# A change to a kernel

A Trainium2 kernel in raw Bass. Each change is traced through the code before it is run; then its result is given, and at the end why.

## The inputs

From the reference program:

~~~python
D_MODEL = 1024
BATCH = 1
SEQ = 256
DEPTH = 1
MEM_LEN = 256
EPS = 1e-6
DA_HEADS = 4
DA_QK_DIM = 64
DA_V_DIM = 2 * DA_QK_DIM
DA_WIDTH = DA_HEADS * DA_V_DIM
QK_WIDTH = DA_HEADS * 2 * DA_QK_DIM
POOL_WINDOWS = (2, 4, 8, 16)
POOL_GROUPS = len(POOL_WINDOWS)
POOL_WIDTH = D_MODEL - DA_WIDTH
POOL_GROUP_DIM = POOL_WIDTH // POOL_GROUPS
MIX_WIDTH = DA_WIDTH + POOL_WIDTH
IN_WIDTH = 2 * QK_WIDTH + DA_WIDTH + POOL_WIDTH
ROPE_THETA = 500000.0
ROPE_DIM = DA_QK_DIM // 4
BLOCK_Q = 128
X_HEADS = 4
X_HEAD_DIM = D_MODEL // X_HEADS
D_FF = -(-(8 * D_MODEL) // (3 * 256)) * 256
DEPTH_2 = 2
RET_HEADS = 4
RET_DK = 128
RET_DV = 128
RET_CHUNK = 128
ROPE_BASE = 10000.0
NSA_HEADS = 8
NSA_KV_GROUPS = 2
NSA_HPG = NSA_HEADS // NSA_KV_GROUPS
NSA_HD = 64
CMP_BLOCK = 32
CMP_STRIDE = 16
SLC_BLOCK = 64
N_SELECT = 8
FORCED_LOCAL = 2
FORCE_BONUS = 1.0e4
WINDOW = 512
Q_BLOCK = 128
HGRN_HEADS = 8
HGRN_DK = D_MODEL // HGRN_HEADS
HGRN_DV = D_MODEL // HGRN_HEADS
HGRN_CHUNK = 64
def setup_inputs(seed=0):
    out = dict(first_inputs(seed))
    for name, value in second_inputs(seed + 1).items():
        if name != "x":
            out[name + "_2"] = value
    return out
def setup_inputs(seed=0):
    import zlib
    import numpy as np
    out = dict(_drawn_inputs(seed))
    spreads = {}
    factors = {'lambda_k1': 2.851,
     'lambda_q2': 3.004,
     'g_subln': 4.361,
     'g_mix_post': 3.166,
     'g_x_pre': 3.662,
     'g_x_post': 11.748,
     'g_ffn_pre': 9.649,
     'g_ffn_post': 20.283,
     'cmp_pos_k_2': 33.501,
     'cmp_w1_k_2': 3.064,
     'cmp_w2_k_2': 2.983,
     'cmp_pos_v_2': 18.45,
     'hgrn_norm_g_2': 67.453,
     'norm_mix_g_2': 2.974,
     'norm_ffn_g_2': 7.033}
    for name, (base, spread) in spreads.items():
        noise = np.random.default_rng([zlib.crc32(name.encode()), seed]).standard_normal(out[name].shape)
        drawn = base * np.exp(spread * noise) if base else spread * noise
        out[name] = __import__('jax').numpy.asarray(drawn.astype(out[name].dtype))
    for name, factor in factors.items():
        out[name] = (out[name] * factor).astype(out[name].dtype)
    return out
~~~

## The kernel

This version passes the check below. Parts that the changes do not touch are left out, as marked.

~~~python
import math
from contextlib import ExitStack
import numpy as np
import concourse.bass as bass
from concourse import mybir
ALU = mybir.AluOpType
ACT = mybir.ActivationFunctionType
AX = mybir.AxisListType.X
F32 = mybir.dt.float32
F32R = mybir.dt.float32r
I32 = mybir.dt.int32
P = 128
D = 1024
S = 256
NT = S // P
KT = D // P
# ... lines 17 to 22 left out
RING = 4
# ... lines 24 to 27 left out
LEVELS = (1, 2, 4, 8, 16, 32, 64)
# ... lines 29 to 33 left out
BASE = {}
# ... lines 35 to 43 left out
PAIRS = {"out": (2, 3, 0, 1), "xo": (0, 1, 2, 3), "eo": (2, 3, 0, 1), "oo": (0, 1, 2, 3)}
N_OF = dict(PHASES, out=4)
LATE_UNIT = {5: BASE["kv5"], 6: BASE["kv6"], 7: BASE["kv6"] + 1}
# ... lines 47 to 60 left out
CONST = {}
# ... lines 62 to 68 left out
GAIN = {}
# ... lines 70 to 76 left out
def bank_reads(u):
    n = [0, 0]
    at = 0
# ... lines 80 to 85 left out
def build(nc, stream, x_in, mem_in, pos_in, gains_in, rows_in, consts_in, poolm_in, wpool_in, retm_in,
# ... lines 87 to 89 left out
    def sem(name):
        if name not in sems:
            sems[name] = ctx.enter_context(nc.semaphore(name))
        return sems[name]
    def sb(stack, name, shape, dt=F32):
        return stack.enter_context(nc.sbuf_tensor("s_" + name, shape, dt))
    with ctx:
# ... lines 97 to 124 left out
        memTh = sb(a_, "memTh", [P, KT, S], F32R)
        memTl = sb(a_, "memTl", [P, KT, S], F32R)
# ... lines 127 to 132 left out
        un = sb(a2, "un", [P, NT, 512])
# ... lines 134 to 144 left out
        px = sb(a3, "px", [P, 2, 2, S])
        pxT = sb(a3, "pxT", [P, 2, 2, S])
# ... lines 147 to 153 stand in the diff
        hb = sb(f_, "hb", [P, 2, 512])
        f_.close()
# ... lines 156 to 174 left out
        on = sb(b_, "on", [P, NT * 4, P])
# ... lines 176 to 185 left out
        nh = sb(b4, "nh", [P, 4, S], F32R)
        nl = sb(b4, "nl", [P, 4, S], F32R)
# ... lines 188 to 191 left out
        c_ = ExitStack()
        qd = sb(c_, "qd", [P, 8, S])
        kd = sb(c_, "kd", [P, 8, S])
        fT = sb(c_, "fT", [P, 8 * S])
        tot = sb(c_, "tot", [P, 8 * S // 2 + 8 * S // 4])
# ... lines 197 to 203 stand in the diff
        DD = ctx.enter_context(nc.psum_tensor("D", [P, 4, 512], F32))
        G, TB = [GT[:, i, :] for i in range(2)], [GT[:, 2 + i, :] for i in range(2)]
        DB = [DD[:, i, :] for i in range(4)]
        hi_ready, lo_ready, unit_done = sem("hi_ready"), sem("lo_ready"), sem("unit_done")
# ... lines 208 to 215 left out
        def same_rows(ap, n):
            return ap.rearrange("p (a b) -> p a b", a=1).broadcast_to([ap.shape[0], n, ap.shape[-1]])
        def second_blocks(ap, s):
            return ap.rearrange("p (b two s) -> p b two s", two=2, s=s)[:, :, 1, :]
# ... lines 220 to 227 left out
        def sum_banks(ph):
            return [banks[k] for k in SUMS[ph]]
        def norm_banks(n):
            if n == 2:
                return [DB[2], DB[3], TB[0], TB[1]]
            ph = {3: "xo", 4: "dn0", 5: "eo", 6: "dn1", 7: "oo"}.get(n)
            return DB if ph is None else [b for k, b in banks.items() if k not in SUMS[ph]]
        def late_kv_bank(j):
            return {5: TB[0], 6: DB[0], 7: DB[1]}[j]
        def wait_sum(eng, ph, c):
            if c < 3:
                eng.wait_ge(sem("sum_done"), 3 * list(SUMS).index(ph) + c + 1)
            else:
                eng.wait_ge(unit_done, sum_at(ph, N_OF[ph] - 1) + 1)
# ... lines 242 to 252 left out
        def _(sp):
# ... lines 254 to 262 left out
            with sp.Fori(1, N_UNITS // RING) as i:
                for j in range(RING):
                    sp.wait_ge(lo_ready, i * RING + (j - RING + 1))
                    sp.dma_start(raw[:, j, :], stream[bass.ds(i * RING + j, 1), :, :]
                                 .rearrange("a p n -> p (a n)")).then_inc(landed[j], 16)
            for u in range(N_UNITS // RING * RING, N_UNITS):
                sp.wait_ge(lo_ready, u - RING + 1)
# ... lines 270 to 276 left out
        def _(pool):
            pool.wait_ge(sem("cst_first_in"), 16)
            def power(name):
                c, n = POW_COL[name], POW_N.get(name, 1)
                pool.wait_ge(ms_ready, pow_at(name) + 1)
                nc.gpsimd.tensor_tensor(rstd[:, c], ms[:, c], const("half")[:, 0:n],
                                        ALU.pow).then_inc(rstd_ready, 1)
            def load_row(r, version):
                pool.wait_ge(sem("x_part"), 4 * version)
# ... lines 286 to 296 stand in the diff
            pool.dma_start(gb[:], rows_in[0, :].partition_broadcast(P)).then_inc(sem("gb_in"), 16)
            power("mem.0")
# ... lines 299 to 327 left out
            pool.dma_start(hgm[:], hgm_in).then_inc(sem("hgm_in"), 16)
            nc.gpsimd.memset(at[:], 0.0).then_inc(sem("at_zero"), 1)
# ... lines 330 to 336 left out
        def _(act):
            def split(u, i=None):
                if u >= N_UNITS:
                    return
                k = 0 if i is None else i
                act.wait_ge(landed[u % RING], k * 16 + 16 * (u // RING + (u % RING > 0)))
                if u >= RING:
                    act.wait_ge(unit_done, k * RING + (u - RING + 1))
                n = KT * NG_COLS if u == NG_UNIT else UNIT
                nc.scalar.activation(whi[:, u % RING, 0:n], raw[:, u % RING, 0:n], ACT.Copy)\
                    .then_inc(hi_ready, 1)
# ... lines 348 to 371 left out
            def evac_rows(u, dst, col, func=ACT.Copy):
                act.wait_ge(unit_done, u + 1)
# ... lines 374 to 377 left out
            def evac(u, dst, func=ACT.Copy, scale=1.0):
                act.wait_ge(unit_done, u + 1)
                nc.scalar.activation(dst, halves(G[bank(u)][:]), func, scale=scale)\
                    .then_inc(bank_read[bank(u)], 1)
            def rope_raw(j, u, buf, which):
                act.wait_ge(unit_done, u + 1)
# ... lines 384 to 390 left out
            def post_squares(ph):
                for c in range(4):
                    wait_sum(act, ph, c)
# ... lines 394 to 402 left out
            def mlp(f):
                u0, p0 = BASE[f"gu{f}"], f * (GU // 2)
                def pair(q, i=None):
# ... lines 406 to 411 left out
                    dst = hTh[:, 2 * q:2 * q + 2, :] if i is None else hTh[:, bass.ds(i * 4 + 2 * q, 2), :]
                    nc.scalar.activation(dst, halves(hb[:, q % 2, :]), ACT.Copy).then_inc(sem("h_hi"), 1)
# ... lines 414 to 425 left out
            for i in range(4):
                norm_hi(0, xTh, (2 * i, 2 * i + 1))
                act.wait_ge(sem(f"first_in{i}"), 16)
                nc.scalar.activation(whi[:, 0, 512 * i:512 * i + 512], raw[:, 0, 512 * i:512 * i + 512],
                                     ACT.Copy).then_inc(sem("first_hi") if i < 3 else hi_ready, 1)
# ... lines 431 to 433 left out
            def evac_scaled(u, dst):
                act.wait_ge(unit_done, u + 1)
                act.wait_ge(rstd_ready, pow_at("x0.1") + 1)
                for t in range(NT):
                    ins = nc.scalar.activation(dst[:, t, :], halves(G[bank(u)][:])[:, t, :], ACT.Copy,
                                               scale=rstd[:, POW_COL[f"x0.{t}"]])
                ins.then_inc(bank_read[bank(u)], 1)
            evac_scaled(u0, vn[:, :, 0:256])
# ... lines 442 to 453 stand in the diff
            rope_raw(0, u0 + 4, qraw, "_a")
            split(u0 + 4 + RING)
            rope_raw(1, u0 + 5, qraw, "_a")
            split(u0 + 5 + RING)
            norm_hi(1, memTh)
# ... lines 459 to 481 left out
            kv0 = BASE["kv"]
            def kv_evac(j):
                if j < 4:
                    evac(kv0 + j, kxT[:, 2 * j:2 * j + 2, :])
                else:
                    evac(kv0 + j, vx[:, :, 256 * (j - 4):256 * (j - 3)])
            def late_kv_evac(j):
                act.wait_ge(unit_done, LATE_UNIT[j] + 1)
                nc.scalar.activation(vx[:, :, 256 * (j - 4):256 * (j - 3)], halves(late_kv_bank(j)[:]), ACT.Copy)\
                    .then_inc(sem("kv_late"), 1)
            kv_evac(0)
            split(kv0 + RING)
            exps(0)
            exps(1)
            for h in range(4):
                kv_evac(h + 1)
                for s in (2 * h, 2 * h + 1):
                    act.wait_ge(sem("da_tr"), s + 1)
                    if s >= 2:
                        act.wait_ge(sem("da_out"), s - 1)
# ... lines 502 to 506 left out
                split(kv0 + 1 + h + RING)
            act.wait_ge(sem("da_nat"), 8)
            nc.scalar.activation(sm[:].rearrange("p a b n -> p (a b n)"), un[:].rearrange("p t n -> p (t n)"),
# ... lines 510 to 520 stand in the diff
            split(sum_at("out", 2) + RING)
            late_kv_evac(6)
            norm_hi(2, xTh)
            split(sum_at("out", 3) + RING)
            split(LATE_UNIT[6] + RING)
            late_kv_evac(7)
            split(LATE_UNIT[7] + RING)
            u0 = BASE["xq"]
            def x_exp(h):
# ... lines 530 to 535 left out
                ins.then_inc(sem("x_exp"), 1)
# ... lines 537 to 550 left out
            x_exp(0)
# ... lines 552 to 590 left out
            act.wait_ge(unit_done, u0 + 6)
# ... lines 592 to 618 left out
            def n_hi(hp):
                act.wait_ge(sem("n_out"), 2 * hp + 2)
                nc.scalar.activation(nh[:, hp, :], n_out_bank(hp), ACT.Copy)\
                    .then_inc(sem("n_hi"), 1)
            def pcT_half(b):
                act.wait_ge(sem("cmp_tr"), b + 1)
                nc.scalar.activation(pcT[0:NCMP, 4 * b:4 * b + 4, :],
                                     DB[2][0:NCMP, :].rearrange("p (k n) -> p k n", k=4), ACT.Copy)\
                    .then_inc(sem("pcT"), 1)
# ... lines 628 to 632 left out
                    .then_inc(sem("npT_a"), 1)
            for s in range(4):
# ... lines 635 to 644 stand in the diff
                    if h < 2:
                        pcT_half(2 + h)
# ... lines 647 to 652 left out
                    elif h < 4:
# ... lines 654 to 660 left out
            nc.scalar.activation(osq, on[:], ACT.Square).then_inc(sem("gn_sq"), 1)
            split(u0 + 13 + RING)
            split(BASE["eo"] + RING)
            for hp in range(2):
                act.wait_ge(sem("ret_T"), hp + 1)
                nc.scalar.activation(xTh[:, 2 * hp:2 * hp + 2, :], halves(DB[hp][:]), ACT.Copy)\
                    .then_inc(sem("ret_hi"), 1)
            split(BASE["eo"] + 1 + RING)
            norm(5, BASE["eo"] + 3, 3)
# ... lines 670 to 673 left out
            for j in range(4):
                split(u0 + j + RING)
                act.wait_ge(bank_read[j % 2], bank_reads(u0 + j + 1)[j % 2])
                nc.scalar.activation(qd[:, 2 * j:2 * j + 2, :], qd[:, 2 * j:2 * j + 2, :], ACT.Silu)\
# ... lines 678 to 713 left out
        def _(dve):
# ... lines 715 to 719 left out
            def split(u, i=None):
                if u >= N_UNITS:
                    return
                k = 0 if i is None else i
                dve.wait_ge(hi_ready, k * RING + (u + 1))
                n = KT * NG_COLS if u == NG_UNIT else UNIT
                nc.vector.tensor_tensor(wlo[:, u % RING, 0:n], raw[:, u % RING, 0:n],
                                        whi[:, u % RING, 0:n], ALU.subtract).then_inc(lo_ready, 1)
# ... lines 728 to 761 left out
            def evac_scaled(u, dst):
                r, n, _ = dst.shape
                dve.wait_ge(unit_done, u + 1)
                nc.vector.tensor_tensor(dst, G[bank(u)][0:r, 0:S * n].rearrange("p (a n) -> p a n", n=S),
                                        same_rows(rb[0:r, :], n), ALU.mult)\
                    .then_inc(bank_read[bank(u)], 1)
# ... lines 768 to 809 left out
            def add_sum(ph, late=None):
                for c in range(4):
                    wait_sum(dve, ph, c)
# ... lines 813 to 824 left out
            def mlp(f):
# ... lines 826 to 828 left out
                def pair(q, i=None):
                    k = 0 if i is None else i
                    gate, up = gate_up_banks(q)
                    dve.wait_ge(unit_done, k * 4 + (u0 + 2 * q + 1))
# ... lines 833 to 839 left out
                    dve.wait_ge(unit_done, k * 4 + (u0 + 2 * q + 2))
# ... lines 841 to 849 left out
                    at_ = slice(2 * q, 2 * q + 2) if i is None else bass.ds(i * 4 + 2 * q, 2)
# ... lines 851 to 869 left out
            for i in range(4):
# ... lines 871 to 873 left out
                else:
                    dve.wait_ge(hi_ready, 1)
                c = slice(512 * i, 512 * i + 512)
                nc.vector.tensor_tensor(wlo[:, 0, c], raw[:, 0, c], whi[:, 0, c], ALU.subtract)\
                    .then_inc(sem("first_lo") if i < 3 else lo_ready, 1)
# ... lines 879 to 884 stand in the diff
            c1, c2 = 201 / 32, 2029 / 2 ** 20
            c3 = two_pi - c1 - c2
# ... lines 887 to 890 left out
            def angle(out_, shift, turn):
# ... lines 892 to 896 left out
                link(nc.vector.scalar_tensor_tensor(out_[:], turns, -c3, out_[:], ALU.mult, ALU.add))
                link(nc.vector.tensor_scalar(out_[:], out_[:], shift, 3.1415925, ALU.add, ALU.min))
# ... lines 899 to 905 stand in the diff
            for j in range(2):
                split(u0 + 2 + j + RING)
# ... lines 908 to 923 left out
            for j in range(4):
# ... lines 925 to 935 left out
                if j == 1:
                    norm_lo(1, memTh, memTl)
# ... lines 938 to 945 left out
                    dve.wait_ge(sem("da_tr"), s - 1)
# ... lines 947 to 954 left out
            kv0 = BASE["kv"]
# ... lines 956 to 964 left out
                    .then_inc(sem("da_probs"), 1)
            def da_copy(s):
# ... lines 967 to 975 stand in the diff
                if h >= 1:
                    da_copy(2 * h - 2)
                    da_copy(2 * h - 1)
                if h < 3:
                    maxes(2 * h + 2)
                    maxes(2 * h + 3)
                    probs(2 * h + 2)
                    probs(2 * h + 3)
                split(kv0 + 1 + h + RING)
            da_copy(6)
            da_copy(7)
            dve.wait_ge(sem("da_sq"), 1)
            heads = un[:].rearrange("p t (h n) -> p (t h) n", n=P)
# ... lines 989 to 994 left out
            nc.vector.tensor_tensor(heads, heads, same_cols(rstd[:, k], P), ALU.mult)\
                .then_inc(sem("da_normed"), 1)
# ... lines 997 to 1002 left out
            split(LATE_UNIT[5] + RING)
# ... lines 1004 to 1011 left out
            split(LATE_UNIT[6] + RING)
            split(LATE_UNIT[7] + RING)
# ... lines 1014 to 1019 left out
            def x_probs(h):
                b = h % 2
                dve.wait_ge(sem("x_exp"), h + 1)
# ... lines 1023 to 1027 left out
            def x_lo(h):
                dve.wait_ge(sem("x_hi"), h + 1)
                nc.vector.tensor_tensor(xTl[:, 2 * h:2 * h + 2, :], halves(DB[2 + h % 2][:]),
                                        xTh[:, 2 * h:2 * h + 2, :], ALU.subtract).then_inc(sem("x_lo"), 1)
# ... lines 1032 to 1210 left out
            nc.vector.tensor_tensor(on[:], on[:], same_cols(rstd[:, k], P), ALU.mult)\
                .then_inc(sem("ret_normed"), 1)
# ... lines 1213 to 1239 left out
            def merge(idx, hg):
                dve.wait_ge(sem("hg_prod"), 2 * idx + hg + 1)
                q4, k4 = qd[:, 4 * hg:4 * hg + 4, :], kd[:, 4 * hg:4 * hg + 4, :]
                if idx == 0:
                    nc.vector.tensor_tensor(q4, q4, fT[:, 1024 * hg:1024 * hg + 1024]
# ... lines 1245 to 1247 left out
                s = LEVELS[idx - 1]
                nb = 1024 // (2 * s)
                tt = t_of[s][:, hg * 2 * nb:(hg + 1) * 2 * nb].rearrange("p (b two) -> p b two", two=2)
                qv = q4.rearrange("p h n -> p (h n)").rearrange("p (b two s) -> p b two s", two=2, s=s)
                kv = k4.rearrange("p h n -> p (h n)").rearrange("p (b two s) -> p b two s", two=2, s=s)
                nc.vector.tensor_tensor(qv[:, :, 1, :], qv[:, :, 1, :],
                                        tt[:, :, 0:1].broadcast_to([P, nb, s]), ALU.mult)
                if s < 64:
                    nc.vector.tensor_tensor(t_of[2 * s][:, hg * nb:(hg + 1) * nb], tt[:, :, 0], tt[:, :, 1],
                                            ALU.mult)
                nc.vector.tensor_tensor(kv[:, :, 0, :], kv[:, :, 0, :],
                                        tt[:, :, 1:2].broadcast_to([P, nb, s]), ALU.mult)\
# ... lines 1260 to 1283 stand in the diff
                    if idx < 8:
                        merge(idx, hg)
                    keep(idx, hg)
                if idx < 6:
                    split(u0 + 8 + idx + RING)
# ... lines 1289 to 1295 left out
            def hg_gated(b):
                t, hh = b % 2, 4 * (b // 2)
                dve.wait_ge(sem("hg_sq"), b + 1)
                ins = nc.vector.reduce_sum(
                    ss[:, 4 * b:4 * b + 4], kd[:, 2 * b:2 * b + 2, :].rearrange("p a (c n) -> p (a c) n", n=P),
                    AX)
                if t == 1:
                    link(ins)
                    mean_square(f"hg{b // 2}", ss[:, 4 * b - 4:4 * b + 4], P)
# ... lines 1305 to 1308 left out
            def hg_scaled(half):
                k = POW_COL[f"hg{half}"]
                dve.wait_ge(rstd_ready, pow_at(f"hg{half}") + 1)
                dve.wait_ge(sem("hg_gated"), 2 * half + 2)
                for t in range(NT):
                    o = oh[:, t, 4 * half:4 * half + 4, :]
# ... lines 1315 to 1343 left out
        def _(pe):
# ... lines 1345 to 1349 left out
            def wait_unit(u, i=None):
                k = 0 if i is None else i
                pe.wait_ge(lo_ready, k * RING + (u + 1))
            def wait_bank(u):
                n = bank_reads(u)[bank(u)]
                if n > 0:
                    pe.wait_ge(bank_read[bank(u)], n)
            def columns(u, act_h, act_l, ready=None):
                hi = whi[:, u % RING, :].rearrange("p (k n) -> p k n", k=KT)
                lo = wlo[:, u % RING, :].rearrange("p (k n) -> p k n", k=KT)
                for f in range(2):
                    for kt in range(KT):
                        if ready is not None and f == 0:
                            pe.wait_ge(ready[0], ready[1] + max(kt + 1, 2))
                        c = slice(P * f, P * f + P)
                        ins = passes(G[bank(u)][:, S * f:S * f + S], (hi[:, kt, c], lo[:, kt, c]),
                                     (act_h[:, kt, :], act_l[:, kt, :]), kt == 0, kt == KT - 1)
                return ins
            def wide_columns(u, o):
                hi = whi[:, u % RING, :].rearrange("p (k n) -> p k n", k=KT)
                lo = wlo[:, u % RING, :].rearrange("p (k n) -> p k n", k=KT)
                c = [slice(P * f, P * f + P) for f in range(2)]
# ... lines 1372 to 1382 left out
            def values_and_gates(u):
                n, c = 256 + NG_COLS, UNIT * (u % RING)
# ... lines 1385 to 1402 stand in the diff
                        c = slice(P * t, P * t + P)
                        ins = passes((G[bank(u)] if o is None else o)[:, 256 * t:256 * t + 256], (act_h[:, kt, c], act_l[:, kt, c]),
                                     (hi[:, kt, :], lo[:, kt, :]), kt == 0, kt == KT - 1)
                return ins
            def unit(u, kind, act_h=None, act_l=None, **kw):
                act_h = xTh if act_h is None else act_h
                act_l = xTl if act_l is None else act_l
# ... lines 1410 to 1418 stand in the diff
            def raw_transposes():
                pe.wait_ge(sem("cst_first_in"), 16)
# ... lines 1421 to 1427 left out
            def first_unit():
# ... lines 1429 to 1432 left out
                for i in range(5):
                    if i < 4:
# ... lines 1435 to 1437 left out
                        else:
                            pe.wait_ge(hi_ready, 1)
# ... lines 1440 to 1442 left out
                    if i >= 1:
# ... lines 1444 to 1446 left out
                        else:
                            pe.wait_ge(lo_ready, 1)
# ... lines 1449 to 1452 left out
                ins.then_inc(unit_done, 1)
            def second_unit(u):
                hi, lo = (w[:, u % RING, :].rearrange("p (k n) -> p k n", k=KT) for w in (whi, wlo))
                o = G[bank(u)]
                pe.wait_ge(hi_ready, u + 1)
# ... lines 1458 to 1469 left out
                ins.then_inc(unit_done, 1)
# ... lines 1471 to 1494 left out
            def first_wide(u, o, n):
                hi, lo = (w[:, u % RING, :].rearrange("p (k n) -> p k n", k=KT) for w in (whi, wlo))
                wait_unit(u)
                for kt in range(KT):
                    pe.wait_ge(sem("norm_hi"), KT * n + kt + 1)
                    for f in range(2):
                        c = slice(P * f, P * f + P)
# ... lines 1502 to 1510 left out
                ins.then_inc(unit_done, 1)
            def first_columns(u, n):
# ... lines 1513 to 1515 left out
                for kt in range(KT):
                    pe.wait_ge(sem("xT_ready"), KT * n + max(kt + 1, 2))
                    for f in range(2):
                        c = slice(P * f, P * f + P)
                        ins = passes(G[bank(u)][:, S * f:S * f + S], (hi[:, kt, c], lo[:, kt, c]),
                                     (xTh[:, kt, :], xTl[:, kt, :]), kt == f == 0, kt == KT - 1 and f == 1)
                ins.then_inc(unit_done, 1)
            def rb_spread(n):
                name = NORMS[n][1]
                pe.wait_ge(rstd_ready, pow_at(name + ".1") + 1)
                for t in range(NT):
# ... lines 1527 to 1533 stand in the diff
                wait_unit(u)
                hi = whi[:, u % RING, :].rearrange("p (k n) -> p k n", k=2)
                lo = wlo[:, u % RING, :].rearrange("p (k n) -> p k n", k=2)
                if first is None:
                    first = 2 * (PAIRS[ph][j] if ph in PAIRS else j)
                for b, o in enumerate(sum_banks(ph)):
# ... lines 1540 to 1545 stand in the diff
                    for kk in range(2):
                        ins = passes(o[:], (act_h[:, first + kk, c], act_l[:, first + kk, c]),
                                     (hi[:, kk, w], lo[:, kk, w]), j == 0 and kk == 0, j == last and kk == 1)
                    if j == last and b < 3:
                        ins.then_inc(sem("sum_done"), 1)
                ins.then_inc(unit_done, 1)
            def mlp(f):
                u0, p0, n = BASE[f"gu{f}"], f * (GU // 2), [3, 5, 7][f]
                def pair(q, i=None):
                    k = 0 if i is None else i
                    for c, read in ((0, "gate_read"), (1, "up_sum")):
                        u = u0 + 2 * q + c
                        if i is None and q == 0 and c == 0:
# ... lines 1559 to 1562 left out
                        if i is None and q == 1 and c == 1:
                            pe.wait_ge(sem("rb_ready"), 2 * f + 1)
                        if i is not None or p0 + q >= 2:
                            pe.wait_ge(sem(read), k * 2 + (p0 + q - 1))
                        wide_columns(u, gate_up_banks(q)[c]).then_inc(unit_done, 1)
# ... lines 1568 to 1605 left out
            for g in range(4):
                c = slice(P * g, P * g + P)
                o = halves(DB[g // 2][:])[:, g % 2, :]
                nc.tensor.matmul(o[:, 0:P], un[:, 0, c], poolm[:, g, 0:P], start=True, stop=True)
                nc.tensor.matmul(o[:, P:S], un[:, 0, c], poolm[:, g, P:2 * P], start=True, stop=False)
                ins = nc.tensor.matmul(o[:, P:S], un[:, 1, c], poolm[:, g, 2 * P:], start=False, stop=True)
# ... lines 1612 to 1621 left out
            unit(BASE["kv"], columns, memTh, memTl)
            def da_scores(s):
# ... lines 1624 to 1632 left out
                for m in range(2):
                    r = slice(64 * m, 64 * m + 64)
                    ins = nc.tensor.matmul(DB[2 * t + m][:, 0:kend], qT[r, h, P * t:P * t + P],
                                           kT[r, h, 0:kend], start=True, stop=True)
                ins.then_inc(sem("da_scores"), 1)
# ... lines 1638 to 1651 stand in the diff
                ins.then_inc(sem("da_out"), 1)
            kv0 = BASE["kv"]
            da_scores(0)
            da_scores(1)
            for h in range(4):
                unit(kv0 + h + 1, columns if h < 3 else rows, memTh, memTl)
# ... lines 1658 to 1666 left out
            sum_unit("out", 0, late=True)
            da_out(6)
            da_out(7)
            def head_transposes(src, waits, signal, pairs, first=0):
                pe.wait_ge(*waits)
                for hp in range(first, first + pairs):
                    for h in (2 * hp, 2 * hp + 1):
                        for t in range(NT):
                            ins = nc.tensor.transpose(DB[hp][:, S * (h % 2) + P * t:S * (h % 2) + P * t + P],
                                                      src(t, h), ident)
# ... lines 1677 to 1684 stand in the diff
            late_kv(6)
            norm_transposes(2)
            late_kv(7)
            u0 = BASE["xq"]
            def x_scores(h):
# ... lines 1690 to 1694 left out
                if h >= 2:
                    pe.wait_ge(sem("x_exp"), h - 1)
# ... lines 1697 to 1711 left out
            def x_out(h):
                pe.wait_ge(sem("x_pT"), h + 1)
                if h >= 2:
                    pe.wait_ge(sem("x_lo"), h - 1)
# ... lines 1716 to 1729 left out
            x_transposes(1)
            x_out(0)
# ... lines 1732 to 1742 stand in the diff
            mlp(0)
            norm_transposes(4)
# ... lines 1745 to 1751 left out
            def ret_out(h):
# ... lines 1753 to 1755 left out
                c = slice(P * h, P * h + P)
# ... lines 1757 to 1811 left out
            def n_out(p):
# ... lines 1813 to 1817 left out
                o, half = n_out_bank(p), (slice(0, 64), slice(64, 128))
# ... lines 1819 to 1826 left out
                for par, r in enumerate(half):
                    idx = 8 * par + 2 * p
# ... lines 1829 to 1849 left out
            for p in range(4):
# ... lines 1851 to 1854 left out
                for h in (2 * p, 2 * p + 1):
# ... lines 1856 to 1859 left out
                    if h < 6:
                        unit(u0 + 8 + h, columns if h < 2 else rows)
# ... lines 1862 to 1872 left out
                    ret_scores(h + 2)
            for b in range(2):
# ... lines 1875 to 1882 stand in the diff
            norm_transposes(5)
            mlp(1)
# ... lines 1885 to 1890 left out
            def level(idx, hg):
                if idx == 0 and hg == 0:
                    pe.wait_ge(sem("xT_ready"), 56)
                if idx == 0:
# ... lines 1895 to 1918 stand in the diff
                    level(idx, hg)
                if idx < 8:
                    unit(u0 + 8 + idx, rows)
            pe.wait_ge(sem("hg_kept"), 18)
            for b in range(2):
                pe.wait_ge(bank_read[b], bank_reads(u0 + 16)[b])
            for b in range(4):
                t = b % 2
                for h in range(4 * (b // 2), 4 * (b // 2) + 4):
                    o, c = DB[b][:, P * (h % 4):P * (h % 4) + P], slice(P * h, P * h + P)
# ... lines 1929 to 1935 stand in the diff
            for j in range(4):
                if j < 2:
                    head_transposes(lambda t, h: oh[:, t, h, :], (sem("hg_normed"), 2 * j + 2), sem("hg_T"),
                                    2, 2 * j)
                pe.wait_ge(sem("hg_lo"), j + 1)
                sum_unit("oo", j, n=7 if j == 3 else None)
            norm_transposes(7)
            mlp(2)
def _constants():
    p = np.arange(P)
    cf = np.zeros((P, N_CONST), np.float32)
    def put(name, a):
        at, n = CONST[name]
        cf[:, at:at + n] = a
# ... lines 1950 to 1961 left out
    put("half", -0.5)
# ... lines 1963 to 1980 left out
    hg = np.zeros((P, 8, P), np.int32)
# ... lines 1982 to 2019 left out
def kernel(**inputs):
# ... lines 2021 to 2024 left out
    def put(name, a):
        at, n = GAIN[name]
# ... lines 2027 to 2036 left out
    cf, pool, ret, hg = _constants()
# ... lines 2038 to 2058 left out
~~~

## The check

Each version is built for the chip and then run in the instruction-level simulator with its race detector on. The run must end, and the outputs must be finite and agree with the reference within bounds. A version can fail by a data race, a semaphore race, a deadlock, NaN or inf, wrong values, a read of memory that it has not written, or a refusal by the build. The simulator fills memory that was never written with NaN and refuses most reads of bytes that still belong to an earlier tile.

## Change 1, to the kernel above

~~~diff
--- before.py
+++ after.py
@@ -147,7 +147,7 @@
         a3.close()
         a_.close()
         f_ = ExitStack()
-        sb(f_, "h_pad", [P, 40])
+        sb(f_, "h_pad", [P, 24])
         hTh = sb(f_, "hTh", [P, FT, S], F32R)
         hTl = sb(f_, "hTl", [P, FT, S], F32R)
         sg = sb(f_, "sg", [P, 2, 512])
@@ -197,7 +197,8 @@
         vh = sb(c_, "vh", [P, NT, D])
         gh = sb(c_, "gh", [P, NT, D])
         hgm = sb(c_, "hgm", [P, 8, P], I32)
-        at = sb(c_, "at", [P, 8, 3, P])
+        at = sb(c_, "at", [P, 8, NT, P])
+        at_off = sb(c_, "at_off", [P, 8, P])
         oh = qd[:].rearrange("p (t a) (b n) -> p t (a b) n", t=NT, n=P)
         c_.close()
         GT = ctx.enter_context(nc.psum_tensor("GT", [P, 4, 512], F32))
@@ -286,11 +287,11 @@
                 pool.dma_start(gb[:], rows_in[r, :].partition_broadcast(P)).then_inc(sem("gb_in"), 16)
             power("x0.0")
             power("x0.1")
-            pool.wait_ge(hi_ready, 3)
+            pool.wait_ge(hi_ready, 2)
             pool.dma_start(posi[:], pos_in.partition_broadcast(P)).then_inc(sem("pos_in"), 16)
             pool.dma_start(gains[:, GAIN["lam"][0]:], gains_in[:, GAIN["lam"][0]:]).then_inc(sem("lam_in"), 16)
             pool.wait_ge(sem("norm_sq"), 4)
-            pool.wait_ge(lo_ready, 5)
+            pool.wait_ge(hi_ready, 5)
             pool.dma_start(y[:], mem_in.rearrange("(t p) d -> p t d", p=P)).then_inc(sem("mem_in"), 16)
             pool.dma_start(poolm[:], poolm_in).then_inc(sem("poolm_in"), 16)
             pool.dma_start(wpool, wpool_in).then_inc(sem("wpool_in"), 16)
@@ -442,12 +443,12 @@
             split(u0 + RING)
             evac_scaled(u0 + 1, vn[:, :, 256:512])
             split(u0 + 1 + RING)
+            for j in range(2):
+                evac_scaled(u0 + 2 + j, un[:, :, 256 * j:256 * j + 256])
+                split(u0 + 2 + j + RING)
             act.wait_ge(sem("angles"), 2)
             nc.scalar.activation(sinT[:], sinT[:], ACT.Sin).then_inc(sem("trig"), 1)
             nc.scalar.activation(cosT[:], cosT[:], ACT.Sin).then_inc(sem("trig"), 1)
-            for j in range(2):
-                evac_scaled(u0 + 2 + j, un[:, :, 256 * j:256 * j + 256])
-                split(u0 + 2 + j + RING)
             act.wait_ge(sem("mem_in"), 16)
             mem_scratch = kxT[:].rearrange("p (c k) n -> p c (k n)", c=4)
             norm_squares(1, y, lambda c: mem_scratch[:, c, :])
@@ -510,11 +511,11 @@
                                  ACT.Square).then_inc(sem("da_sq"), 1)
             split(sum_at("out", 0) + RING)
             split(sum_at("out", 1) + RING)
-            late_kv_evac(5)
             for hp in range(2):
                 act.wait_ge(sem("da_T"), hp + 1)
                 nc.scalar.activation(xTh[:, 2 * hp:2 * hp + 2, :], halves(DB[hp][:]), ACT.Copy,
                                      scale=small[:, 20:21]).then_inc(sem("da_hi"), 1)
+            late_kv_evac(5)
             split(LATE_UNIT[5] + RING)
             post_squares("out")
             norm_squares(2, xn, lambda c: chunk(y, c), 1)
@@ -635,10 +636,10 @@
                 n_exp(s)
             act.wait_ge(sem("cmp_shift"), 1)
             nc.scalar.activation(pc[:], pc[:], ACT.Exp, scale=0.125).then_inc(sem("cmp_exp"), 1)
+            pcT_half(0)
             rope_raw(1, u0 + 7, braw, "_b")
+            pcT_half(1)
             split(u0 + 7 + RING)
-            pcT_half(0)
-            pcT_half(1)
             for p in range(4):
                 for h in (2 * p, 2 * p + 1):
                     npT_slc(h)
@@ -879,6 +880,7 @@
             split(1)
             split(2)
             split(3)
+            split(4)
             dve.wait_ge(sem("pos_in"), 16)
             dve.wait_ge(sem("cst_in"), 16)
             two_pi = 2.0 * math.pi
@@ -899,7 +901,6 @@
                 nc.vector.tensor_scalar(out_[:], out_[:], -3.1415925, None, ALU.max).then_inc(sem("angles"), 1)
             angle(sinT, 0.0, 0.0)
             u0 = BASE["in"]
-            split(u0 + RING)
             split(u0 + 1 + RING)
             dve.wait_ge(sem("angles"), 1)
             angle(cosT, math.pi / 2, 0.25)
@@ -967,9 +968,9 @@
                 h, t = s // 2, s % 2
                 dve.wait_ge(sem("da_out"), s + 1)
                 nc.vector.tensor_copy(un[:, t, P * h:P * h + P], TB[t][:, 256:384]).then_inc(sem("da_nat"), 1)
-            split(kv0 + RING)
             maxes(0)
             maxes(1)
+            split(kv0 + RING)
             probs(0)
             probs(1)
             for h in range(4):
@@ -1260,24 +1261,30 @@
                     .then_inc(sem("hg_merged"), 1)
                 dve.wait_ge(sem("hg_merged"), 2 * idx + hg + 1)
             def keep(idx, hg):
+                half, g4 = P // 2, slice(4 * hg, 4 * hg + 4)
                 if idx == 8:
                     dve.wait_ge(sem("hg_prod"), 2 * idx + hg + 1)
-                    nc.vector.tensor_copy(at[:, 4 * hg:4 * hg + 4, 2, :],
-                                          DB[2 * hg][:].rearrange("p (h n) -> p h n", h=4))\
+                    nc.vector.tensor_copy(at_off[:, g4, :], DB[2 * hg][:].rearrange("p (h n) -> p h n", h=4))\
                         .then_inc(sem("hg_kept"), 1)
                     return
-                for t in range(NT):
-                    keys = P - LEVELS[idx - 1] if idx else P
-                    dst, mask = at[0:keys, 4 * hg:4 * hg + 4, t, :], same_rows(hgm[:, idx, :], 4)[0:keys]
-                    if idx == 0:
-                        ins = nc.vector.copy_predicated(dst, mask, DB[2 * hg + t][:].rearrange(
-                            "p (h n) -> p h n", h=4))
-                    else:
-                        s = LEVELS[idx - 1]
-                        ins = nc.vector.copy_predicated(
-                            dst.rearrange("p h (b two s) -> p h b two s", two=2, s=s)[:, :, :, 1, :],
-                            mask.rearrange("p h (b two s) -> p h b two s", two=2, s=s)[:, :, :, 1, :],
-                            DB[2 * hg + t][0:keys, 0:256].rearrange("p (h b s) -> p h b s", h=4, s=s))
+                if idx == 7:
+                    for t in range(NT):
+                        ins = nc.vector.tensor_copy(at[0:half, g4, t, half:P], DB[2 * hg + 1][half * t:half * t + half, 0:256]
+                                                    .rearrange("p (h n) -> p h n", h=4))
+                else:
+                    blocks = at[:, g4, :, :].rearrange("p h t n -> p (h t) n")
+                    for part in range(2):
+                        k = slice(half * part, half * part + half)
+                        dst, mask = blocks[k, :, k], same_rows(hgm[k, idx, k], 2 * 4)
+                        src = DB[2 * hg + idx % 2][k, :]
+                        if idx == 0:
+                            src = src.rearrange("p (a n) -> p a n", a=8)
+                        else:
+                            s = LEVELS[idx - 1]
+                            dst = dst.rearrange("p a (b two s) -> p a b two s", two=2, s=s)[:, :, :, 1, :]
+                            mask = mask.rearrange("p a (b two s) -> p a b two s", two=2, s=s)[:, :, :, 1, :]
+                            src = src[:, 0:256].rearrange("p (a b s) -> p a b s", a=8, s=s)
+                        ins = nc.vector.copy_predicated(dst, mask, src)
                 ins.then_inc(sem("hg_kept"), 1)
             for idx in range(9):
                 for hg in range(2):
@@ -1385,18 +1392,19 @@
                 hi, lo = (w[:].rearrange("p r n -> p (r n)")[:, c:c + KT * n].rearrange("p (k n) -> p k n", n=n)
                           for w in (whi, wlo))
                 wait_unit(u + 1)
-                wait_bank(u)
-                wait_bank(u + 1)
                 for t in range(NT):
+                    wait_bank(u + t)
                     for kt in range(KT):
                         c = slice(P * t, P * t + P)
                         ins = passes(G[t][:, 0:n], (xTh[:, kt, c], xTl[:, kt, c]), (hi[:, kt, :], lo[:, kt, :]),
                                      kt == 0, kt == KT - 1)
                 ins.then_inc(unit_done, 2)
-            def rows(u, act_h, act_l, ready=None, o=None):
+            def rows(u, act_h, act_l, ready=None, o=None, between=None):
                 hi = whi[:, u % RING, :].rearrange("p (k n) -> p k n", k=KT)
                 lo = wlo[:, u % RING, :].rearrange("p (k n) -> p k n", k=KT)
                 for t in range(NT):
+                    if between is not None and t == 1:
+                        between()
                     for kt in range(KT):
                         if ready is not None and t == 0:
                             pe.wait_ge(ready[0], ready[1] + kt + 1)
@@ -1410,9 +1418,9 @@
                 wait_unit(u)
                 wait_bank(u)
                 kind(u, act_h, act_l, **kw).then_inc(unit_done, 1)
-            def late_kv(j):
+            def late_kv(j, between=None):
                 wait_unit(LATE_UNIT[j])
-                rows(LATE_UNIT[j], memTh, memTl, o=late_kv_bank(j)).then_inc(unit_done, 1)
+                rows(LATE_UNIT[j], memTh, memTl, o=late_kv_bank(j), between=between).then_inc(unit_done, 1)
             def keep_clock(bank_, times):
                 for _ in range(times):
                     nc.tensor.matmul(bank_[:], ident, same_rows(cst[:, 0:256], 2), start=True, stop=True)
@@ -1527,7 +1535,7 @@
                     ins = nc.tensor.transpose(DB[3][:, P * t:P * t + P],
                                               rstd[:, POW_COL[f"{name}.{t}"]].broadcast_to([P, P]), ident)
                 ins.then_inc(sem("rb_spread"), 1)
-            def sum_unit(ph, j, act_h=None, act_l=None, first=None, late=False, n=None):
+            def sum_unit(ph, j, act_h=None, act_l=None, first=None, late=False, n=None, between=None, scores=None):
                 act_h = xTh if act_h is None else act_h
                 act_l = xTl if act_l is None else act_l
                 u, last = sum_at(ph, j), N_OF[ph] - 1
@@ -1540,6 +1548,10 @@
                     c, w = slice(P * (b // 2), P * (b // 2) + P), slice(512 * (b % 2), 512 * (b % 2) + 512)
                     if n is not None and b == 3:
                         chunk_transposes(n, 0)
+                    if between is not None and b == 2:
+                        between()
+                    if scores is not None and b >= 2:
+                        pe.wait_ge(sem(scores), b + 1)
                     if late and SUMS[ph][b][0] == "G":
                         k = int(SUMS[ph][b][1])
                         pe.wait_ge(bank_read[k], bank_reads(BASE[ph])[k])
@@ -1638,14 +1650,14 @@
             def da_transposes(s):
                 t = s % 2
                 pe.wait_ge(sem("da_probs"), s + 1)
-                if s >= 2:
-                    pe.wait_ge(sem("da_nat"), s - 1)
                 for b in range(t + 1):
                     ins = nc.tensor.transpose(TB[t][:, P * b:P * b + P], sm[:, t, 0, P * b:P * b + P], ident)
                 ins.then_inc(sem("da_tr"), 1)
             def da_out(s):
                 h, t = s // 2, s % 2
                 pe.wait_ge(sem("aT"), s + 1)
+                if s >= 2:
+                    pe.wait_ge(sem("da_nat"), s - 1)
                 for b in range(t + 1):
                     ins = nc.tensor.matmul(TB[t][:, 256:384], aT[:, t, P * b:P * b + P],
                                            vn[:, b, P * h:P * h + P], start=(b == 0), stop=(b == t))
@@ -1677,8 +1689,8 @@
                     ins.then_inc(signal, 1)
             sum_unit("out", 1)
             pe.wait_ge(sem("da_nat"), 7)
-            late_kv(5)
-            head_transposes(lambda t, h: un[:, t, P * h:P * h + P], (sem("da_normed"), 1), sem("da_T"), 2)
+            late_kv(5, lambda: head_transposes(lambda t, h: un[:, t, P * h:P * h + P], (sem("da_normed"), 1),
+                                               sem("da_T"), 2))
             for j in range(2):
                 pe.wait_ge(sem("da_lo"), j + 1)
                 sum_unit("out", 2 + j)
@@ -1732,11 +1744,12 @@
             x_scores(3)
             x_transposes(2)
             x_out(1)
+            pe.wait_ge(sem("x_lo"), 1)
+            sum_unit("xo", 0, scores="x_exp")
             x_transposes(3)
             x_out(2)
             x_out(3)
-            pe.wait_ge(sem("x_exp"), 4)
-            for j in range(4):
+            for j in range(1, 4):
                 pe.wait_ge(sem("x_lo"), j + 1)
                 sum_unit("xo", j)
             norm_transposes(3)
@@ -1875,8 +1888,8 @@
                 pe.wait_ge(bank_read[b], bank_reads(BASE["eo"])[b])
             pe.wait_ge(sem("n_lo"), 4)
             sum_unit("eo", 0, nh, nl, 0)
-            sum_unit("eo", 1, nh, nl, 2)
-            head_transposes(lambda t, h: on[:, 4 * t + h, :], (sem("ret_normed"), 1), sem("ret_T"), 2)
+            sum_unit("eo", 1, nh, nl, 2, between=lambda: head_transposes(
+                lambda t, h: on[:, 4 * t + h, :], (sem("ret_normed"), 1), sem("ret_T"), 2))
             for j in range(2):
                 pe.wait_ge(sem("ret_lo"), j + 1)
                 sum_unit("eo", 2 + j, n=5 if j else None)
@@ -1895,24 +1908,31 @@
                     pe.wait_ge(sem("hg_in"), 6 + 2 * hg)
                 if idx >= 1:
                     pe.wait_ge(sem("hg_merged"), 2 * (idx - 1) + hg + 1)
-                if idx >= 1:
-                    pe.wait_ge(sem("hg_kept"), 2 * (idx - 1) + hg + 1)
+                if idx >= 2:
+                    pe.wait_ge(sem("hg_kept"), 2 * (idx - 2) + hg + 1)
+                half = P // 2
                 for h in range(4 * hg, 4 * hg + 4):
-                    c = P * (h % 4)
                     if idx == 8:
+                        c = P * (h % 4)
                         ins = nc.tensor.matmul(DB[2 * hg][:, c:c + P], kd[:, h, 0:P], qd[:, h, P:S],
                                                start=True, stop=True)
+                    elif idx == 7:
+                        for t in range(NT):
+                            c = half * (h % 4)
+                            ins = nc.tensor.matmul(DB[2 * hg + 1][half * t:half * t + half, c:c + half],
+                                                   kd[:, h, P * t:P * t + half], qd[:, h, P * t + half:P * t + P],
+                                                   start=True, stop=True)
                     else:
+                        w = half if idx == 0 else half // 2
                         for t in range(NT):
-                            tk = slice(P * t, P * t + P)
-                            if idx == 0:
-                                queries, w, keys = qd[:, h, tk], P, P
-                            else:
-                                queries, w = second_blocks(qd[:, h, tk], LEVELS[idx - 1]), P // 2
-                                keys = P - LEVELS[idx - 1]
-                            c = w * (h % 4)
-                            ins = nc.tensor.matmul(DB[2 * hg + t][0:keys, c:c + w], kd[:, h, P * t:P * t + keys],
-                                                   queries, start=True, stop=True)
+                            c = w * (2 * (h % 4) + t)
+                            for part in range(2):
+                                tk = slice(P * t + half * part, P * t + half * part + half)
+                                queries = qd[:, h, tk]
+                                if idx >= 1:
+                                    queries = second_blocks(queries, LEVELS[idx - 1])
+                                ins = nc.tensor.matmul(DB[2 * hg + idx % 2][half * part:half * part + half, c:c + w],
+                                                       kd[:, h, tk], queries, start=True, stop=True)
                 ins.then_inc(sem("hg_prod"), 1)
             for idx in range(9):
                 for hg in range(2):
@@ -1929,7 +1949,7 @@
                     if t == 0:
                         ins = nc.tensor.matmul(o, at[:, h, 0, :], vh[:, 0, c], start=True, stop=True)
                     else:
-                        nc.tensor.matmul(o, at[:, h, 2, :], vh[:, 0, c], start=True, stop=False)
+                        nc.tensor.matmul(o, at_off[:, h, :], vh[:, 0, c], start=True, stop=False)
                         ins = nc.tensor.matmul(o, at[:, h, 1, :], vh[:, 1, c], start=False, stop=True)
                 ins.then_inc(sem("hg_out"), 1)
             keep_clock(TB[0], 2)
~~~

### Trace

1. Hunks in order.
- a: `h_pad` 40 to 24 columns; shifts `hTh`, `hTl`, `sg`, `hb`.
- b: `at` split into `at` [P,8,2,P] and `at_off` [P,8,P].
- c: Pool waits become `hi_ready` 2 and `hi_ready` 5.
- d to f: ScalarE reorders: `Sin` after the `un` evacuations; `late_kv_evac(5)` after the `da_hi` copies; `pcT_half(0/1)` earlier.
- g to i: VectorE `split(4)` before the `pos_in` wait; `split(kv0 + RING)` after `maxes`.
- j: `keep` rewritten; reads DB[2hg + idx%2], writes `at`, `at_off`.
- k to n: `wait_bank(u + t)` per tile; `between` and `scores` hooks.
- o: `da_nat` wait moves from `da_transposes` to `da_out`; TB[t].
- p to r: `head_transposes` inside `late_kv(5)` and `sum_unit("eo", 1)`; `sum_unit("xo", 0)` earlier.
- s, t: `level` rewritten, `hg_kept` wait two levels back; final matmul reads `at_off`.

2. Hunk o. Does the removed wait leave TB[t] open to two engines? TensorE `da_transposes(s)` writes `TB[t][:, P*b:P*b+P]`, columns 0 to 255 at most. VectorE `da_copy(s)` reads `TB[t][:, 256:384]` after `da_out` reaches s+1, then increments `da_nat`. Both lie in one 2 KiB bank, on all 128 partitions. The old wait `da_nat >= s-1` held transpose s until `da_copy(s-2)`, of the same t, had completed. The new wait sits in `da_out`, so it protects the matmul into columns 256:384 but no longer the transposes.

3. What else stands before transpose s? It waits `da_probs >= s+1`. The VectorE order by hand:
- `maxes(0)`, `maxes(1)`, split, `probs(0)`, `probs(1)`.
- h=0: no copy; `probs(2)`, `probs(3)`; split(kv0+5).
- h=1: `da_copy(0)`, `da_copy(1)`, `probs(4)`, `probs(5)`.
- h=2: `da_copy(2)`, `da_copy(3)`, `probs(6)`, `probs(7)`.
- h=3: `da_copy(4)`, `da_copy(5)`; then `da_copy(6)`, `da_copy(7)`.

`probs(2)` is issued before `da_copy(0)`. So `da_probs >= 3` says nothing about `da_copy(0)`. Likewise `probs(4)` precedes `da_copy(2)` and `probs(6)` precedes `da_copy(4)`. In each case the copy of s-2 comes after the increment that releases transpose s.

4. Is there an order through TensorE's own stream? `da_copy(0)` needs `da_out(0)`. The TensorE loop lines 1658 to 1666 are left out. In the passing version transpose 2 waited on `da_nat >= 1`, which needs `da_out(0)` complete; without a deadlock, `da_out(0)` must be issued before `da_transposes(2)` on TensorE. So `da_copy(0)` is released by `da_out(0)` and transpose 2 follows on TensorE. Between them the printed loop head has `unit(kv0 + h + 1, ...)`. For h=1 that is unit kv0+2: `wait_unit` needs `lo_ready >= kv0+3`. VectorE passed that value long before, since `split(kv0 + RING)` precedes `probs(0)`. `wait_bank` waits on `bank_read`, raised by ScalarE's `kv_evac`, which does not wait on `da_nat`. ScalarE's printed waits in that loop are `da_tr` and `da_out`; its `da_nat` wait, for 8, comes after the loop. `da_out(1)` has s < 2 and no `da_nat` wait. No printed line orders `da_copy(0)` before transpose 2.

5. The reverse order: is `da_copy(0)` held until after transpose 2? Its printed wait is `da_out >= 1` only. A line `dve.wait_ge(sem("da_tr"), s - 1)` appears before `kv0`, in one of the helpers whose definition is left out. Called with s = 2 or 3 before `da_copy(0)`, it needs `da_tr` of 1 or 2, below the 3 that transpose 2 gives. `split(kv0+5)` waits on `hi_ready` from ScalarE's split at the end of its h=0 trip, after `da_tr >= 2` only. The top of the VectorE loop body shows nothing more. Neither order exists.

6. Consequence. Transpose 2 writes TB[0] columns 0:128 while `da_copy(0)` may read TB[0] columns 256:384. The Trainium skill, page "PSUM — Partial Sum Buffer", states that a TensorE write and a VectorE read on one bank and quadrant collide even at disjoint columns, and that guards must go by bank rather than by address. The bytes are disjoint, so values stay right where the two do not overlap, but the accesses are unordered on the bank. The same holds for s=3 (TB[1], columns 0:256 against `da_copy(1)`). For later s, `da_out(s-2)` waits `da_nat >= s-3`, which covers copy s-4 only; copy s-2 stays open up to s=7. This is a PSUM bank race.

7. Hunk c. `y` is loaded after `norm_sq >= 4` and `hi_ready >= 5` rather than `lo_ready >= 5`. `hi_ready >= 5` follows ScalarE's `split(u0 + RING)`, after `unit_done` of the first unit. The earlier users of `y` are left out. For `posi`: VectorE `split(4)` needs `hi_ready` 5, which needs `rstd_ready` for `x0.1`; Pool issues that power before its new wait, so no cycle forms.

8. Hunks e and p. `head_transposes` writes DB[0], DB[1] between the two accumulation groups of `late_kv(5)` in TB[0]; those are other banks, so the written-bits of TB[0] stay. It waits `da_normed`, which needs `da_sq`; ScalarE issues the square before the two splits. VectorE raises `da_normed` before `split(LATE_UNIT[5] + RING)`. ScalarE now does `da_hi` (needs `da_T`) before `late_kv_evac(5)` (needs `unit_done`), matching TensorE's new order. No cycle appears.

9. Hunks s and j. Level idx writes DB[2hg + idx%2]; idx 7 uses 2hg+1, idx 8 uses 2hg. The previous user of that bank is idx-2, and `hg_kept >= 2(idx-2)+hg+1` is that keep: for idx=2, hg=1 the value 2, which is `keep(0,1)`; for idx=8, hg=1 the value 14, `keep(6,1)`. Columns: idx 0, w=64, c up to 448, 512 in all; idx 1 to 6, w=32, 256 in all, matching `a=8`. Operand `kd[:, h, tk]` is [128,64] into 64 partitions at 0 or 64. `at_off` is written whole by `keep(8, hg)` and read after `hg_kept >= 18`. The lower-left block of `at` keeps the memset zero. `dst` and `mask` both start at partition `half*part`. For idx 7, t=1, the copy moves partitions 64:128 of PSUM to 0:64 of SBUF; the Trainium skill does not say that this is refused. The idx 7 copy drops the mask, which at s=64 would select the whole block of keys 0:64 and queries 64:128.

10. Remaining hunks. `sum_unit("xo", 0)` waits `x_exp >= 3` and `>= 4` before banks 2 and 3; `SUMS` is left out, so banks 0 and 1 cannot be checked. `h_pad` moves aliased tensors by 64 bytes; some of the overlapped tensors are left out. `pcT_half(0)` waits `cmp_tr`, whose producer is left out. Total size of `at` plus `at_off` is unchanged at 12 KiB per partition.

11. Weighing. The unordered pair of steps 2 to 6 rests on printed lines and occurs in the first attention block, ahead of the cross-attention, MLP and `level` changes. A refusal of the partition-shifted copy in step 9 would come earlier but is only possible. The main doubt is whether the check flags disjoint columns of one bank when the two accesses do not overlap in time. The forecast is a data race on TB[t], transpose s against `da_copy(s-2)`.

Verdict before the run: it fails with a data race (chance of passing: 30 in 100).

### Result

The version failed with a data race.

~~~text
PsumBankConflict: PSUM bank conflict (core 0): DVE READ(GT) and the earlier PE WRITE(GT) both use PSUM bank 2, partitions 0-31, and nothing orders them: the earlier instruction is PE instruction #600 and engine DVE is only synchronized with PE instructions through #593.
Prior Instruction I-3631 :  PE Matmult wait:S[da_probs]>=3 out=[dt.float32@GT_set+1024:[[2048, 128], [1, 128]]] in=[dt.float32@s_cst_set:[[425, 128], [1, 128]], dt.float32@s_sm_set:[[1024, 128], [1, 128]]] start_tensor_calc=True stop_tensor_calc=True is_transpose=True tile_size=(128, 128) tile_position=(0, 0)  update:S[da_tr]++1
Current Instruction I-1552 : DVE TensorCopy wait:S[da_out]>=1 out=[dt.float32@s_un_set:[[1024, 128], [1, 128]]] in=[dt.float32@GT_set+1280:[[2048, 128], [1, 128]]]  update:S[da_nat]++1
~~~

## Trying a fix

Steps 2 to 6 found this fault. PE instruction #600, the transpose waiting `da_probs` >= 3, is transpose s=2 into `TB[0]` at GT+1024; the DVE copy waiting `da_out` >= 1 is `da_copy(0)` at GT+1280, same bank. The repair restores the `da_nat` wait before the transposes.

~~~diff
--- before.py
+++ after.py
@@ -1651,4 +1651,6 @@
                 t = s % 2
                 pe.wait_ge(sem("da_probs"), s + 1)
+                if s >= 2:
+                    pe.wait_ge(sem("da_nat"), s - 1)
                 for b in range(t + 1):
                     ins = nc.tensor.transpose(TB[t][:, P * b:P * b + P], sm[:, t, 0, P * b:P * b + P], ident)
@@ -1657,6 +1659,4 @@
                 h, t = s // 2, s % 2
                 pe.wait_ge(sem("aT"), s + 1)
-                if s >= 2:
-                    pe.wait_ge(sem("da_nat"), s - 1)
                 for b in range(t + 1):
                     ins = nc.tensor.matmul(TB[t][:, 256:384], aT[:, t, P * b:P * b + P],
~~~

`da_nat` >= s-1 means that `da_copy(s-2)`, the last reader of the same `TB[t]`, has completed before transpose s, for every s from 2 to 7. `da_out(s)` follows that transpose on TensorE, so it needs no second wait. This order passed before the change, so a deadlock is unlikely. The main risk is a second fault in the later, partly unprinted stages: the early `sum_unit("xo", 0)`, the earlier `pcT_half` calls, or the rewritten `keep` with its partition-shifted copy. Chance of passing: 72 in 100.

The patched version passed the check.

The run confirms that the restored wait cures the conflict and that nothing later in the patched version fails the check; it was not run on a chip. The patch takes back the move of the `da_nat` wait and gives up the overlap of transpose s with `da_copy(s-2)`. The other hunks passed only together, so none is proven alone. The printed code shows no second place to mend.

## Why change 1 failed

The deciding rule is in the message and in the Trainium skill, page "PSUM — Partial Sum Buffer": two engines on one bank and quadrant must be ordered, even at disjoint columns. Before the change, the wait in `da_transposes` held transpose 2 until `da_nat >= 1`.

A chip would be harmed whenever the two overlap (not run): that page reports a collision error and mostly wrong data for the reader.

The trace in hindsight. Steps 2 to 6 decided it: step 3 showed `probs(2)` ahead of `da_copy(0)`, and step 6 named the reported pair and bank. One claim of step 4 is not borne out.

Step 4 inferred the TensorE order across left-out lines; the message agrees that `da_out(0)` precedes the transpose. It does not bear out the placing of unit kv0+2 between them: if #593 is `da_out(0)`, six instructions lie between it and #600, while a unit has at least 16 matmuls. `da_out(6)` and `da_out(7)` standing after the loop also point to `da_out(0)` being issued after that unit. The conclusion that no order exists is unaffected. Step 5 guessed the helper that holds the `da_tr` wait. Steps 7 and 10 rested on left-out lines.

The result settles step 11's doubt: the check flags disjoint columns of one bank when nothing orders them. The build accepted the partition-shifted copy of step 9, and the patched version keeps it.

To carry over. When a wait that guards a PSUM tile is moved later, check every access that it no longer holds back against the other engine's accesses to that bank, at each index at which the wait applied; each such pair on one bank and quadrant needs some order, whatever its addresses.
